# A change to a kernel

A Trainium2 kernel in raw Bass. Each change is traced through the code before it is run; then its result is given, and at the end why.

## The inputs

From the reference program:

~~~python
D_MODEL = 1024
BATCH = 1
SEQ = 256
DEPTH = 2
CHUNK = 64
PLE_DIM = 256
EPS = 1e-6
NEG_INF = -1e30
RET_HEADS = 4
RET_QK_DIM = 64
RET_V_DIM = 128
RET_ROPE_THETA = 10000.0
CA_HEADS = 8
CA_HEAD_DIM = 64
CA_BACK_CHUNKS = 8
CA_MAX_REL = 128
SW_Q_HEADS = 16
SW_KV_HEADS = 2
SW_HEAD_DIM = 64
SW_WINDOW = 128
SW_BACK_CHUNKS = SW_WINDOW // CHUNK - 1
ROPE_THETA = 500000.0
ROPE_DIM = SW_HEAD_DIM // 4
MOE_GROUPS = 4
MOE_EXPERTS_PER_GROUP = 4
MOE_TOP_K = 2
MOE_D_FF = 512
N_EVEN = (DEPTH + 1) // 2
N_ODD = DEPTH // 2
EVEN_IN_WIDTH = 2 * RET_HEADS * RET_QK_DIM + 2 * RET_HEADS * RET_V_DIM + 3 * CA_HEADS * CA_HEAD_DIM
EVEN_MIX_WIDTH = RET_HEADS * RET_V_DIM + CA_HEADS * CA_HEAD_DIM
ODD_IN_WIDTH = (SW_Q_HEADS + 2 * SW_KV_HEADS) * SW_HEAD_DIM
ODD_MIX_WIDTH = SW_Q_HEADS * SW_HEAD_DIM
kernel_name = "hybrid_streaming_retention_chunkattn_swa_hmoe"
~~~

The reference program's inputs, by name, type and shape:

~~~text
x: float32 [1, 256, 1024]
p: float32 [2, 1, 256, 256]
norm_mix: float32 [2, 1024]
norm_ffn: float32 [2, 1024]
norm_ple: float32 [2, 1024]
final_norm: float32 [1024]
even_w_in: float32 [1, 1024, 3072]
even_ret_gn: float32 [1, 512]
even_rel_bias: float32 [1, 8, 257]
even_w_out: float32 [1, 1024, 1024]
odd_w_qkv: float32 [1, 1024, 1280]
odd_b_qkv: float32 [1, 1280]
odd_sinks: float32 [1, 16]
odd_w_out: float32 [1, 1024, 1024]
odd_b_out: float32 [1, 1024]
moe_w_group: float32 [2, 1024, 4]
moe_b_group: float32 [2, 4]
moe_w_router: float32 [2, 1024, 4, 4]
moe_b_router: float32 [2, 4, 4]
moe_w_gate: float32 [2, 4, 4, 1024, 512]
moe_w_up: float32 [2, 4, 4, 1024, 512]
moe_w_down: float32 [2, 4, 4, 512, 1024]
ple_w_proj: float32 [2, 256, 1024]
ple_w_gate: float32 [2, 1024, 1024]
~~~

## The kernel

This version passes the check below. Parts that the changes do not touch are left out, as marked.

~~~python
from contextlib import ExitStack
import numpy as np
import concourse.bass as bass
from concourse import mybir
F32 = mybir.dt.float32
F32R = mybir.dt.float32r
I32 = mybir.dt.int32
ALU = mybir.AluOpType
ACT = mybir.ActivationFunctionType
AX = mybir.AxisListType
P = 128
D = 1024
KD = D // P
SEQ = 256
TT = SEQ // P
# ... lines 16 to 20 left out
HD = 64
# ... lines 22 to 26 left out
NE = G * E
FF = 512
KF = FF // P
PD = 256
BLK = 64
SLOTS = 2 * SEQ
LAST = SLOTS - BLK
# ... lines 34 to 50 left out
def place_units():
    slot, before, landed, second = {}, {}, {}, {}
    last, firsts, seconds = {}, [0] * NSLOT, [0] * NSLOT
    def place(n, s):
# ... lines 55 to 58 left out
        if any(u0 <= n < u0 + 3 * NE for u0 in (U_MOE0, U_MOE1)) and not in_one(n):
            seconds[s] += 16
            second[n] = seconds[s]
# ... lines 62 to 65 left out
    for u0, after, slots in ((U_MOE0, U_GATE0, BETWEEN_SLOTS), (U_MOE1, U_GATE1, END_SLOTS)):
        for q, n in enumerate(n for n in expert_units(u0) if n not in OUTSIDE):
            place(n, MOE_SLOTS[q % NSLOT])
        for n, s in enumerate(slots):
            place(after + n, s)
    return slot, before, landed, second
# ... lines 72 to 75 left out
def constants():
# ... lines 77 to 85 left out
        half = dim // 2
# ... lines 87 to 94 left out
    c[:, C_PM] = i % BLK
# ... lines 96 to 98 left out
    for n, h in enumerate((0, 2, 1, 3)):
# ... lines 100 to 108 left out
    return bass.AP(skewed.tensor, P - 1, [[REL_W - 1, P], [P * REL_W, CH], [1, 2 * P]])
def head0(g, i):
    return g + 2 * i if g < 2 else g % 2 + 2 * (2 * ((g - 2) // 2) + i)
def probs_bank(g):
    return 6 if g % 2 == 0 else (0 if g == 1 else 2)
def odd_group(n):
    t, j = divmod(n, 4)
    g, par = divmod(j, 2)
    return t, g, [8 * g + par + 2 * i for i in range(4)]
OV_STEPS = {"products": ["gate_up", "turned", "y", "scattered"],
            "copies": ["rows", "tanh", "y_out"],
            "vectors": ["spread", "gates", "ag", "act", "first_onehots", "onehots", "hidden", "y_low"]}
def ov_count(b, step):
    name = next(n for n in OV_STEPS if step in OV_STEPS[n])
# ... lines 123 to 128 stand in the diff
    return 2 * (1 - t) + half
def gate_bank(t, half):
    return (4, 0)[t] + half
LAST_PIECES = ((gate_bank(1, 1), 512, 768), (5, 768, 896), (6, 896, D))
def build(nc, x, p, norm_mix, norm_ffn, norm_ple, final_norm, even_w_in, even_ret_gn, even_rel_bias, even_w_out,
          odd_w_qkv, odd_b_qkv, odd_sinks, odd_w_out, odd_b_out, moe_w_group, moe_b_group, moe_w_router,
          moe_b_router, moe_w_gate, moe_w_up, moe_w_down, ple_w_proj, ple_w_gate, const, decay, flip, out, rel_rows):
    wg_d = moe_w_gate.rearrange("l g e d f -> (l g e) d f")
    wu_d = moe_w_up.rearrange("l g e d f -> (l g e) d f")
    wd_d = moe_w_down.rearrange("l g e f d -> (l g e) f d")
    with ExitStack() as ctx:
        def sb(name, shape, dt=F32):
            return ctx.enter_context(nc.sbuf_tensor(name, shape, dt))
        named = {}
        def sem(name):
            if name not in named:
                named[name] = ctx.enter_context(nc.semaphore(name))
            return named[name]
        W = sb("weights", [P, NSLOT, UN])
        H = sb("residual", [P, TT, D])
        XB = sb("normalised", [P, 2 * TT * D])
        C = sb("constants", [P, C_N])
        NW = sb("norm_weights", [P, 6, KD])
        GN = sb("ret_gn", [P, 4])
        WRP = sb("router_weights", [P, 2 * KD * 20 + 12])
        WR = WRP[:, 0:2 * KD * 20].rearrange("p (l k n) -> p l k n", l=2, k=KD)
# ... lines 155 to 167 left out
        YS = sb("expert_outputs", [P, 2, FF], F32R)
        ACTO = sb("hidden_turned_odd", [P, KF, BLK])[:, :, :]
        ACTT = (sb("hidden_turned", [P, KF, BLK])[:, :, :], ACTO)
        SPREAD = sb("spread_gates", [P, 2 * SEQ])[:, :]
        PTMP = SPREAD[:, 0:SEQ]
        PT2 = sb("scatter_onehots", [P, 2, SEQ], F32R)
        TH, US = (sb(name, [P, 256])[:, :] for name in ("gate_tanh", "hidden"))
        AG = C[:, C_COSR:C_COSR + 256]
        PHT = sb("gather_onehots", [P, TT, SLOTS], F32R)
        YSPLIT = (YS, PHT)
        HALVES = (slice(0, BLK), slice(BLK, P))
        with nc.sbuf_tensor("ple_weights_first", [P, D], F32) as WP0:
            pass
        XE = sb("expert_rows", [P, 2, KD, BLK])
        XO = XE[:, 0, :, :]
# ... lines 183 to 191 left out
        SM = RT[:, 80:144].rearrange("p (n h) -> p n h", n=4)
        ES = RT[:, 144:176].rearrange("p (t h) -> p t h", t=TT)
        B = [ctx.enter_context(nc.psum_tensor(f"bank{n}", [P, 512], F32)) for n in range(8)]
        XT = XB[:, TT * D:2 * TT * D].rearrange("p (k s) -> p k s", k=KD)
# ... lines 196 to 239 left out
        XS = XB[:, 0:KD * SLOTS].rearrange("p (k s) -> p k s", k=KD)
# ... lines 241 to 243 left out
        PH = PHT[:, :, :]
        HSP = [HL[:, part] for part in range(2)]
# ... lines 246 to 257 left out
        def tok(t):
            return slice(t * P, (t + 1) * P)
# ... lines 260 to 265 left out
        def used(n):
            for l, u0 in ((0, U_MOE0), (1, U_MOE1)):
                if u0 <= n < u0 + 3 * NE:
                    e, m = divmod(n - u0, 3)
                    return "y_ready" if m == 2 else "gate_up_ready", NE * l + e + 1
# ... lines 271 to 294 left out
        def _(sp):
# ... lines 296 to 304 left out
            def cols(n, w, a, width=512):
                put(n, unit(n)[:, 0:KD * width].rearrange("p (k n) -> p k n", k=KD),
                    w[:, a:a + width].rearrange("(p k) n -> p k n", p=P))
            def rows(n, w, a):
                put(n, unit(n).rearrange("p (k n) -> p k n", k=KD), w[:, a:a + 512].rearrange("(k p) n -> p k n", p=P))
# ... lines 310 to 316 left out
            def experts(l, u0):
# ... lines 318 to 325 left out
                def half_reusable(n, half):
# ... lines 327 to 332 left out
                    else:
                        l0, e0, m0 = before[0]
                        done = ("y_halves", "y_ready") if m0 == 2 else ("gate_up_halves", "gate_up_ready")
# ... lines 336 to 398 left out
                with sp.If(novf > 0):
                    sp.wait_ge(sem("y_ready"), NE * (l + 1))
                    sp.wait_ge(sem("gate_up_ready"), NE * (l + 1))
# ... lines 402 to 407 left out
                    sp.wait_ge(sem("moe_ready"), 2 * l + 2)
            sp.dma_start(H[:, 0, :], x[0, 0:P, :]).then_inc(sem("x0_landed"), 16)
            order = [0, 512, 1536, 2048, 2560, 1024]
            for quarter in range(4):
                if quarter == 2:
                    sp.dma_start(H[:, 1, :], x[0, P:SEQ, :]).then_inc(sem("x1_landed"), 16)
                sp.dma_start(unit(U_IN).rearrange("p (k n) -> p k n", k=KD)[:, 2 * quarter:2 * quarter + 2, :],
# ... lines 415 to 421 left out
            rows(U_OUT0, even_w_out[0], 0)
            rows(U_OUT0 + 1, even_w_out[0], 512)
            experts(0, U_MOE0)
            def ple(l, gate, halves):
# ... lines 426 to 429 left out
                put(halves, unit(halves)[:, 0:2 * D], side_product[l].rearrange("p t n -> p (t n)"))
            ple(0, U_GATE0, U_HALVES0)
            sp.dma_start(unit(U_HALVES0)[:, 2 * D:4 * D].rearrange("p (k n) -> p k n", k=KD),
# ... lines 433 to 435 left out
            rows(U_OUT1, odd_w_out[0], 0)
            rows(U_OUT1 + 1, odd_w_out[0], 512)
# ... lines 438 to 440 left out
            sp.dma_start(out[0, tok(0), :], OUTB[:, 0, :]).then_inc(sem("stored"), 16)
            sp.wait_ge(sem("out_ready"), 2)
            sp.dma_start(out[0, tok(1), 384:D], OUTB[:, 1, 384:D]).then_inc(sem("stored"), 16)
            sp.wait_ge(sem("stored"), 48)
        @block.gpsimd
        def _(pool):
# ... lines 447 to 460 left out
            for n, w in enumerate((norm_mix, norm_ffn, norm_ple)):
                for l in range(2):
                    if n + l > 0:
                        pool.dma_start(NW[:, 3 * l + n, :], w[l].rearrange("(p k) -> p k", p=P)).then_inc(small, 16)
# ... lines 465 to 479 left out
            def experts(l):
# ... lines 481 to 485 left out
                pool.wait_ge(sem("moe_ready"), 2 * (l + 1))
# ... lines 487 to 505 left out
        def _(pe):
            def transposes(kn, t, banks):
# ... lines 508 to 513 left out
                for half in range(2):
                    for kk in range(4):
                        mm = pe.transpose(B[banks[half]][:, tok(kk)], H[:, t, 4 * half + kk:D:KD], ident)
# ... lines 517 to 520 left out
            def project_part(n, t, bank, half, done, steps=(0, 4), width=512, first=0):
# ... lines 522 to 524 left out
                w = unit(n)[:, first:first + KD * width].rearrange("p (k n) -> p k n", k=KD)
                ks = range(4 * half, 4 * half + 4)
                for k in ks[steps[0]:steps[1]]:
                    mm = pe.matmul(B[bank][:, 0:width], XT[:, k, tok(t)], w[:, k, :], start=(k == 0), stop=(k == KD - 1))
# ... lines 529 to 533 left out
            def first_quarter(quarter):
                pe.wait_ge(first_unit_landed(quarter), 16)
                w = unit(U_IN).rearrange("p (k n) -> p k n", k=KD)
                for k in range(2 * quarter, 2 * quarter + 2):
                    mm = pe.matmul(B[0][:, :], XT[:, k, tok(0)], w[:, k, :], start=(k == 0), stop=(k == KD - 1))
# ... lines 539 to 545 left out
            def turned_unit(u, pair):
                if pair == 0:
                    s, v = landed(U_IN + u)
                    pe.wait_ge(s, v)
                pe.wait_ge(sem("in_by_act" if pair else "in_by_dve"), u - 1)
                w = unit(U_IN + u).rearrange("p (k n) -> p k n", k=KD)
                for c in range(2):
                    for k in range(KD):
                        mm = pe.matmul(B[2 * (u % 2) + pair][:, c * SEQ:(c + 1) * SEQ], w[:, k, tok(2 * pair + c)],
                                       XT[:, k, :], start=(k == 0), stop=(k == KD - 1))
                mm.then_inc(sem("in_ready"), 1)
            def rstd_row():
                for t in range(TT):
                    mm = pe.matmul(B[4][:, tok(t)], rstd(0, t).to_broadcast([P, P]), ident, start=True, stop=True)
# ... lines 560 to 567 left out
            def turn_rows(src, t, bank, name):
                for c in range(4):
                    mm = pe.transpose(B[bank][:, tok(c)], src[:, t, c * P:(c + 1) * P], ident)
# ... lines 571 to 592 left out
            def values0(g):
# ... lines 594 to 598 left out
                for i in range(len(heads)):
                    for n in range(kt):
                        for m in (g, g + 1):
                            h = head0(m, i)
                            mm = pe.matmul(B[7][64 * (h % 2):64 * (h % 2) + 64, tok(h // 2)], AV[:, n, h * HD:(h + 1) * HD],
# ... lines 604 to 622 left out
            def retention_values():
# ... lines 624 to 626 left out
                for t in range(TT):
                    for n in range(RH):
                        h = (0, 2, 1, 3)[n]
                        dst, v = B[6 + t][:, h * RV:(h + 1) * RV], slice(h * RV, (h + 1) * RV)
                        mm = pe.matmul(dst, RP0[:, n, tok(t)], RVV[:, 0, v], start=True, stop=(t == 0))
# ... lines 632 to 696 left out
            def experts(l, u0):
                kn, out, done = 3 * l + 1, (U_OUT0, U_OUT1)[l], f"out{l}_ready"
                def logits(t, half):
                    pe.wait_ge(sem("xT_by_act" if half else "xT_by_dve"), 2 * kn + t + 1)
                    for k in range(4 * half, 4 * half + 4):
                        a, q = 20 * (KD * l + k), slice(32 * (k % 4), 32 * (k % 4) + 32)
                        mm = pe.matmul(B[0][q, tok(t)], WRP[:, a:a + 32], XT[:, k, tok(t)], start=(half == 0), stop=(half == 1))
                    if half == 1:
                        mm.then_inc(sem("logit_parts"), 1)
                def whole_logits(t):
                    pe.wait_ge(sem("logits_moved"), 2 * l + t + 1)
                    pe.matmul(B[0][:, SEQ + 20 * t:SEQ + 20 * t + 20], LSB[:, tok(t)], C[:, C_SEL:C_SEL + 20],
# ... lines 709 to 715 left out
                def side_part(t, half, k):
                    mm = pe.matmul(B[4 + 2 * t + half][:, :], PINT[:, k, tok(t)], WPL[k][:, half * 512:(half + 1) * 512],
# ... lines 718 to 753 left out
                pe.wait_ge(sem("chosen"), 3 * l + 3)
                pe.matmul(B[1][:, 0:3 * NE].rearrange("p (n e) -> p n e", n=3), one,
                          SUMS1.unsqueeze(1).to_broadcast([P, 3, NE]), start=False, stop=True).then_inc(sem("ranks_ready"), 1)
                side_part(1, 0, 1)
                side_part(1, 1, 0)
                side_part(1, 1, 1)
                def gathered_part(k, t):
                    for part in range(2):
                        mm = pe.matmul(B[rows_bank(k)][:, :], HSP[part][:, t, k:D:KD], PH[:, t, :], start=(t + part == 0),
                                       stop=(t + part == TT))
                    if t == 1:
                        mm.then_inc(sem("rows_ready"), 1)
                def gathered_first(t):
                    pe.wait_ge(sem("onehots_ready"), 2 * l + t + 1)
# ... lines 768 to 780 stand in the diff
                    pe.wait_ge(sem("rows_by_act"), 4 * (l + 1))
                    pe.wait_ge(sem("rows_by_dve"), 4 * (l + 1))
                    for c in range(4):
                        pe.matmul(B[4][:, tok(c)], RT[:, 404 + c:405 + c].to_broadcast([P, P]), ident, start=True, stop=True)
# ... lines 785 to 792 stand in the diff
                            a = k * FF + j * (FF // 2)
                            mm = pe.matmul(bank[j * BLK:(j + 1) * BLK, :].rearrange("p (m f) -> p m f", m=2), rows[:, k, :],
                                           W[:, slots, a:a + FF // 2], start=(k == 0), stop=(k == KD - 1))
                        if k == KD // 2 - 1 and halves is not None:
                            mm.then_inc(halves, 1)
                    return mm
                def turned_back():
                    for c in range(2):
                        mm = pe.transpose(B[6][:, c * P:(c + 1) * P], US[:, c:2 * P:2], ident)
                    return mm
                def down(bank, hid, rows, second, halves):
                    for f in range(KF):
                        if f == KF // 2:
                            second()
                        for half in range(2):
                            mm = pe.matmul(bank[half * BLK:(half + 1) * BLK, :], hid[:, 2 * (f % 2) + f // 2, :],
                                           rows(f)[:, half * 512:(half + 1) * 512], start=(f == 0), stop=(f == KF - 1))
                        if f == KF // 2 - 1 and halves is not None:
                            mm.then_inc(halves, 1)
                    return mm
                def open_sums(t):
                    for half in range(2):
                        r = slice(64 * half, 64 * half + 64)
                        mm = pe.matmul(B[sum_bank(t, half)][:, :], ZERO[r, 0:1].to_broadcast([64, P]), ZERO[r, 0:1].to_broadcast([64, 512]),
                                       start=True, stop=False)
                    mm.then_inc(sem("sums_open"), 1)
                def scatter_half(par, t, half, stop=False):
                    return pe.matmul(B[sum_bank(t, half)][:, :], PT2[:, par, tok(t)], YSPLIT[half][:, par, :],
                                     start=False, stop=stop)
                def scatter(par, t):
                    scatter_half(par, t, 0)
                    return scatter_half(par, t, 1)
# ... lines 825 to 828 left out
                def pair(n):
                    return slice(SLOT[n], SLOT[n + 1] + 1, SLOT[n + 1] - SLOT[n])
# ... lines 831 to 851 left out
                def scattered(e):
                    pe.wait_ge(sem("pt2_ready"), NE * l + e - 1)
                    pe.wait_ge(sem("ys_low_ready"), 2 * (NE * l + e - 1))
# ... lines 855 to 858 left out
                def step(e):
                    def v(after=0):
                        return NE * l + e + after
                    if 2 <= e < NE:
# ... lines 863 to 867 left out
                        gate_up(B[gu_bank(e)], XE[:, e % 2], pair(n), lambda: second_half(e, n), sem("gate_up_halves"))\
                            .then_inc(sem("gate_up_ready"), 1)
# ... lines 870 to 873 left out
                    if e >= 1:
                        n = u0 + 3 * (e - 1) + 2
                        if n in OUTSIDE:
                            pe.wait_ge(sem("down2_landed"), 16 * (l + 1))
                        else:
                            wait_unit(n)
                        pe.wait_ge(sem("actt_ready"), v())
                        if v() >= 2 and e < NE:
                            pe.wait_ge(sem("ys_low_ready"), 2 * v(-1))
                        def second():
                            if e == NE - 1:
                                turned(NE)
                            if n in OUTSIDE:
                                pe.wait_ge(sem("down2_rest_landed"), 32 * (l + 1))
                            else:
                                wait_second(n)
# ... lines 890 to 905 stand in the diff
                    gate_up(B[gu_bank(e)], XE[:, e], pair(n), lambda: wait_second(n, n + 1), None, (1,))\
# ... lines 907 to 920 stand in the diff
                spread()
                other_rows(1)
                for e in range(1, NE + 1):
                    step(e)
                pe.wait_ge(sem("table_ready"), 2 * l + 2)
                novf = pe.value_load(TBL[0:1, 16:17], min_val=0, max_val=MAXOV - 1)
                with pe.If(novf > 0):
                    pe.wait_ge(sem("ys_low_ready"), 2 * NE * (l + 1))
                    pe.drain().then_inc(ov_sem(l, "used"), 1)
                    with pe.Fori(0, novf) as b:
                        pe.wait_ge(ov_sem(l, "landed"), b * 48 + 48)
                        ov_wait(pe, l, b, "rows")
                        gate_up(B[4], XO, slice(0, 2), lambda: None, None).then_inc(ov_sem(l, "products"), 1)
                        ov_wait(pe, l, b, "act")
                        pe.matmul(B[7][:, :], PT2[:, 1, 0:P], YS[:, 1, :], start=True, stop=True)
                        turned_back().then_inc(ov_sem(l, "products"), 1)
                        ov_wait(pe, l, b, "hidden")
                        down(B[7], ACTT[0], lambda f: W[:, 2, f * D:(f + 1) * D], lambda: None, None).then_inc(ov_sem(l, "products"), 1)
                        ov_wait(pe, l, b, "y_low")
                        ov_wait(pe, l, b, "onehots")
                        scatter(0, 0)
# ... lines 942 to 953 stand in the diff
                    pe.wait_ge(sem("xT_by_act" if half else "xT_by_dve"), 2 * kn + t + 1)
                    project_part(gate + n, t, gate_bank(t, n), half, "pg_ready")
                transposes(kn, 0, (gate_bank(0, 0), gate_bank(0, 1)))
                gate_part(0, 0, 0)
                transposes(kn, 1, (gate_bank(1, 0), gate_bank(1, 1)))
                gate_part(0, 0, 1)
                project_rows(gate + 1, 0, gate_bank(0, 1), "pg_ready")
                xt_ready(kn, 1)
                project_rows(gate, 1, gate_bank(1, 0), "pg_ready")
                if l == 0:
                    transposes(3, 0, (6, 7))
                if l == 0:
                    project_rows(gate + 1, 1, gate_bank(1, 1), "pg_ready")
                else:
                    s, v = landed(gate + 1)
                    pe.wait_ge(s, v)
                    w = unit(gate + 1).rearrange("p (k n) -> p k n", k=KD)
                    for bank, a, b in LAST_PIECES:
                        if bank == 5:
                            pe.wait_ge(sem("pg_tanh"), 6)
                        for k in range(KD):
                            mm = pe.matmul(B[bank][:, 0:b - a], XT[:, k, tok(1)], w[:, k, a - 512:b - 512],
                                           start=(k == 0), stop=(k == KD - 1))
# ... lines 977 to 979 left out
            def turn_q(t, half, bank):
                pe.wait_ge(sem("q1_rotated"), 3 * t + 2 + half)
                for c in range(4):
                    mm = pe.transpose(B[bank][:, tok(c)], Q1[:, t, (4 * half + c) * P:(4 * half + c + 1) * P], ident)
                mm.then_inc(sem("q1_turned"), 1)
            def turn_k(t, bank):
                pe.wait_ge(sem("q1_rotated"), 3 * t + 1)
                for g in range(SKV):
                    mm = pe.transpose(B[bank][:, tok(g)], KDUP[:, t, g].rearrange("p r n -> p (r n)"), ident)
                mm.then_inc(sem("k1_turned"), 1)
            def scores1(n):
# ... lines 991 to 996 left out
                for i, even_head in enumerate(even_heads):
                    c = even_head // 2
                    for par in range(2):
                        r, bank = slice(64 * par, 64 * par + 64), B[4 + par]
                        if t == 0:
                            mm = pe.matmul(bank[:, tok(i)], Q1T[r, c, 0:P], K1T[r, g, 0:P], start=True, stop=True)
                        else:
                            pe.matmul(bank[0:64, tok(i)], Q1T[r, c, P:P + 64], K1M[r, g, :], start=True, stop=True)
                            mm = pe.matmul(bank[64:P, tok(i)], Q1T[r, c, P + 64:SEQ], K1T[r, g, P:SEQ], start=True, stop=True)
                        if i == 3:
                            mm.then_inc(sem("s1_ready"), 1)
            def probs1(n):
# ... lines 1009 to 1011 left out
                for i in range(4):
                    mm = pe.transpose(B[2 + n % 2][:, tok(i)], SC1[n % 2][:, tok(i)], ident)
# ... lines 1014 to 1082 left out
        def _(act):
# ... lines 1084 to 1091 left out
            def xt_evac(kn, t, bank):
                act.wait_ge(sem("hT_ready"), 2 * (2 * kn + t) + 2)
                for kk in range(4):
                    i = act.activation(XT[:, 4 + kk, tok(t)], B[bank][:, tok(kk)], ACT.Copy, scale=NW[:, kn, 4 + kk:5 + kk])
                i.then_inc(sem("xT_by_act"), 1)
            def copy(dst, src):
                return act.activation(dst, src, ACT.Copy)
            act.dma_start(NW[:, 0, :], norm_mix[0].rearrange("(p k) -> p k", p=P)).then_inc(sem("first_norm_landed"), 16)
            act.dma_start(REL[:, 0:257], even_rel_bias[0]).then_inc(sem("rel_moved"), 16)
            act.wait_ge(sem("start_set"), 1)
            copy(SC0[1][:, 0:1], SC0[0][:, 0:1])
# ... lines 1103 to 1110 left out
            def in_evac(u):
                act.wait_ge(sem("rstd_ready"), 2)
                act.wait_ge(sem("in_ready"), 2 * u + 2)
                act.activation(dst[u][:, 1, :], B[2 * (u % 2) + 1][:, :], ACT.Copy, scale=rstd(0, 1)).then_inc(sem("in_by_act"), 1)
# ... lines 1115 to 1125 left out
            def pt_evac0(g):
# ... lines 1127 to 1129 left out
                copy(PT0[g % 2][:, :], B[probs_bank(g)][:, :]).then_inc(sem("pt0_copied"), 1)
            def rg_tanh(t):
                act.wait_ge(sem("in_ready"), 10 + t + 1)
                act.wait_ge(sem("start_set"), 5)
                act.activation(THR[:, t, :], B[2 + t][:, :], ACT.Tanh, scale=HR0[:, t:t + 1]).then_inc(sem("rg_tanh"), 1)
            def mix_evac0(t):
                act.wait_ge(sem("pv0_ready"), 2 + 4 * t)
                copy(XT[:, 4:8, tok(t)], quad(B[7])).then_inc(sem("mix0T_by_act"), 1)
# ... lines 1138 to 1140 left out
            copy(RT4[:, 2:4, :].rearrange("p c s -> p (c s)"), B[5][:, :]).then_inc(sem("rqkT_by_act"), 1)
            act.wait_ge(sem("in_ready"), 6)
            copy(AQT[:, 2:4, :].rearrange("p c s -> p (c s)"), B[1][:, :]).then_inc(sem("in_by_act"), 1)
# ... lines 1144 to 1160 left out
            def experts(l, u0):
                kn = 3 * l + 1
                for t in range(TT):
# ... lines 1164 to 1167 left out
                    act.activation(HSP[0][:, t, :], H[:, t, :], ACT.Copy, scale=rstd(kn, t)).then_inc(sem("hs_high"), 1)
                    if t == 0:
                        act.wait_ge(sem("pT_ready"), l + 1)
                        copy(PINT.rearrange("p k s -> p (k s)"), B[1][:, :]).then_inc(sem("pT_copied"), 1)
                for t in range(TT):
                    for half in range(2):
                        act.wait_ge(sem("side_ready"), 4 * l + 2 * t + half + 1)
                        copy(SIDE[t][half], B[4 + 2 * t + half][:, :]).then_inc(sem("side_copied"), 1)
                def rows(e, off=None, part=slice(0, KD), done="xe_ready"):
                    if off is None:
                        off = act.value_load(TBL[0:1, e:e + 1], min_val=0, max_val=LAST)
                    if NE * l + e >= 2:
                        act.wait_ge(sem("gate_up_ready"), NE * l + e - 1)
                    copy(XE[:, e % 2, part], XS[:, part, bass.ds(off, BLK)]).then_inc(sem(done), 1)
                def seed(t):
# ... lines 1183 to 1202 stand in the diff
                        act.activation(RT[:, 20:28], RT[:, 20:28], ACT.Exp).then_inc(sem("g_exp"), 1)
                        act.wait_ge(sem("second_below_first"), l + 1)
                        act.activation(RT[:, 84:86], RT[:, 84:86], ACT.Exp).then_inc(sem("second_exp"), 1)
                        seed(0)
                act.wait_ge(sem("srow_ready"), l + 1)
                copy(SROW.rearrange("p c s -> p (c s)"), B[4][:, :])
                act.activation(WROW.rearrange("p c s -> p (c s)"), B[7][:, :], ACT.Copy, scale=0.5).then_inc(sem("srow_copied"), 1)
                def step(e):
                    v = NE * l + e
                    if e < NE:
                        act.wait_ge(sem("gate_up_ready"), v + 1)
                        if v >= 1:
                            act.wait_ge(sem("ag_ready"), v)
                        act.activation(TH, B[gu_bank(e)][:, 0:256], ACT.Tanh, scale=0.5).then_inc(sem("th_ready"), 1)
                    if e < NE - 2:
                        rows(e + 2)
                    if 1 <= e <= NE:
# ... lines 1220 to 1227 stand in the diff
                novf = act.value_load(TBL[0:1, 16:17], min_val=0, max_val=MAXOV - 1)
                with act.If(novf > 0):
                    act.wait_ge(sem("sc_done"), (NE - 1) * (l + 1))
                    with act.Fori(0, novf) as b:
                        off = act.value_load(TBL[0:1, bass.ds(b + 17, 1)], min_val=0, max_val=LAST)
                        act.wait_ge(ov_sem(l, "used"), b + 1)
                        copy(XO, XS[:, :, bass.ds(off, BLK)]).then_inc(ov_sem(l, "copies"), 1)
                        ov_wait(act, l, b, "gate_up")
                        act.activation(TH, B[4][:, 0:256], ACT.Tanh, scale=0.5).then_inc(ov_sem(l, "copies"), 1)
                        ov_wait(act, l, b, "y")
                        copy(YS[HALVES[0], 0, :], B[7][HALVES[0], :])
                        copy(PHT[HALVES[1], 0, :], B[7][HALVES[1], :]).then_inc(ov_sem(l, "copies"), 1)
            def summed_rows(l, t):
                act.wait_ge(sem("moe_ready"), 2 * l + t + 1)
                copy(H[:, t, 512:D], B[sum_bank(t, 1)][:, :]).then_inc(sem("sums_by_act"), 1)
# ... lines 1243 to 1247 left out
            def gate_tanh(l, t, half):
                act.wait_ge(sem("rstd_ready"), 2 * (3 * l + 2) + t + 1)
                act.wait_ge(sem("pg_ready"), 4 * l + 2 * t + half + 1)
                act.activation(THG[:, t, half * 512:(half + 1) * 512], B[gate_bank(t, half)][:, :], ACT.Tanh,
                               scale=rstd(3 * l + 2, t)).then_inc(sem("pg_tanh"), 1)
# ... lines 1253 to 1265 left out
            def q_evac(t, bank):
                act.wait_ge(sem("q1_turned"), 2 * t + 2)
                copy(Q1T[:, 4:8, tok(t)], quad(B[bank])).then_inc(sem("q1T_by_act"), 1)
            def exps1(n):
# ... lines 1270 to 1273 left out
                for i, h in enumerate(heads):
                    act.activation(SC1[n % 2][:, tok(i)], B[4 + n % 2][:, tok(i)], ACT.Exp, bias=SM[:, t, h:h + 1],
                                   scale=HD ** -0.5, accum_out=SM[:, 2 + t, h:h + 1]).then_inc(sem("s1_exp"), 1)
# ... lines 1277 to 1279 left out
            def pt_evac1(n):
# ... lines 1281 to 1283 left out
                copy(PT1[n % 2], B[2 + n % 2][:, :]).then_inc(sem("pt1_copied"), 1)
            def mix_evac(t):
                act.wait_ge(sem("pv1_ready"), 3 * t + 1)
                copy(XT[:, 4 * t:4 * t + 4, tok(t)], quad(B[7 * t])).then_inc(sem(f"mix1T_half{t}"), 1)
# ... lines 1288 to 1316 left out
            def last_tanh(c):
                bank, a, b = LAST_PIECES[c]
                act.wait_ge(sem("pg_ready"), 8 + c)
                act.activation(THG[:, 1, a:b], B[bank][:, 0:b - a], ACT.Tanh, scale=rstd(5, 1)).then_inc(sem("pg_tanh"), 1)
# ... lines 1321 to 1331 left out
            act.activation(OUTB[:, 1, 0:384], OUTB[:, 1, 0:384], ACT.Copy, scale=rstd(6, 1)).then_inc(sem("out_by_act"), 1)
            act.wait_ge(sem("out_by_act"), 1)
            act.dma_start(out[0, tok(1), 0:384], OUTB[:, 1, 0:384]).then_inc(sem("stored"), 16)
        @block.vector
        def _(dve):
# ... lines 1337 to 1346 left out
            def xt_evac(kn, t, bank):
                dve.wait_ge(sem("hT_ready"), 2 * (2 * kn + t) + 1)
                dve.tensor_tensor(XT[:, 0:4, tok(t)], quad(B[bank]), NW[:, kn, 0:4].unsqueeze(2).to_broadcast([P, 4, P]),
# ... lines 1350 to 1353 left out
            def summed_rows(t):
                dve.tensor_copy(H[:, t, 0:512], B[sum_bank(t, 0)][:, :]).then_inc(sem("h_updates"), 2)
# ... lines 1356 to 1370 left out
            dve.memset(WRP[:, 2 * KD * 20:], 0.0).then_inc(sem("start_set"), 1)
            dve.tensor_scalar(ZERO[:, :], C[:, C_ONE:C_ONE + 1], 0.0, None, ALU.mult).then_inc(sem("start_set"), 1)
            dst = {0: STG[0], 1: RVV, 4: AV}
            def keys_evac(pair):
                dve.wait_ge(sem("in_ready"), 7 + pair)
                dve.wait_ge(sem("rqk_turned"), 3)
                dve.tensor_tensor(AKT[:, 2 * pair:2 * pair + 2, :], B[2 + pair][:, :].rearrange("p (c s) -> p c s", c=2),
# ... lines 1378 to 1427 left out
            def ret_evac(t):
                dve.wait_ge(sem("ret_turned"), t + 1)
                dve.tensor_tensor(XT[:, 0:4, tok(t)], quad(B[1 + 2 * t]), GN[:, 0:4].unsqueeze(2).to_broadcast([P, 4, P]),
# ... lines 1431 to 1466 left out
            for t in range(TT):
                for h in range(RH):
                    c = slice(h * RV, (h + 1) * RV)
                    i = dve.tensor_scalar(RET[:, t, c], B[6 + t][:, c], BNA[:, t, h, 0:1], BNR[:, 4 * t + h:4 * t + h + 1],
                                          ALU.subtract, ALU.mult)
# ... lines 1472 to 1494 left out
            def experts(l, u0):
                kn = 3 * l + 1
                def rows_low(t, a=0, b=KD):
                    cols = lambda ap: ap.rearrange("p (m k) -> p m k", k=KD)[:, :, a:b]
                    dve.wait_ge(sem("hs_high"), 2 * l + t + 1)
                    dve.scalar_tensor_tensor(out=cols(HSP[1][:, t, :]), in0=cols(H[:, t, :]), scalar=rstd(kn, t),
                                             in1=cols(HSP[0][:, t, :].bitcast(F32)), op0=ALU.mult, op1=ALU.subtract)\
                        .then_inc(sem("hs_low"), 1)
                def logits_moved(t):
                    dve.wait_ge(sem("logit_parts"), 2 * l + t + 1)
                    dve.tensor_copy(LSB[:, tok(t)], B[0][:, tok(t)]).then_inc(sem("logits_moved"), 1)
# ... lines 1506 to 1574 left out
                dve.wait_ge(sem("ranks_ready"), l + 1)
                slots = B[1][:, 0:2 * NE].rearrange("p (t e) -> p t e", t=TT).unsqueeze(1).to_broadcast([P, 2, TT, NE])
                both = lambda a: RT[:, a:a + 64].rearrange("p (r t e) -> p r t e", r=2, t=TT)
                dve.tensor_tensor(both(244), both(180), slots, ALU.mult)
                then(dve.tensor_copy(OFF, B[1][:, 2 * NE:3 * NE]))
                then(dve.tensor_reduce(RT[:, 404:408], RT[:, 244:308].rearrange("p (n e) -> p n e", n=4), AX.X, ALU.add))
                dve.wait_ge(sem("iota_ready"), 2 * (l + 1))
                for t in range(TT):
                    then(dve.tensor_scalar(TMP[:, t, :], IOTA, S2[:, t, :], None, ALU.is_equal))
                    dve.scalar_tensor_tensor(out=PH[:, t, :], in0=IOTA, scalar=S1[:, t, :], in1=TMP[:, t, :],
                                             op0=ALU.is_equal, op1=ALU.add).then_inc(sem("onehots_ready"), 1)
                one = slice(0, 1)
                dve.memset(CI[:, NE - 1:NE], float(SLOTS))
                dve.tensor_copy(CI[:, 0:NE - 1], OFF[:, 1:NE])
                then(dve.tensor_scalar(OFW, OFF, float(LAST), None, ALU.min))
# ... lines 1590 to 1596 stand in the diff
                rows_evac(3)
                then(dve.tensor_reduce(GX, LG, AX.X, ALU.max))
                dve.tensor_tensor(GB, LG, wide(GX, 4), ALU.subtract).then_inc(sem("g_below_max"), 1)
                then(dve.tensor_tensor(SLT, O1, LE, ALU.mult))
                then(dve.tensor_reduce(M1, SLT, AX.X, ALU.add))
                then(dve.tensor_tensor(SLT, O2, LE, ALU.mult))
                then(dve.tensor_reduce(M2, SLT, AX.X, ALU.add))
                dve.tensor_tensor(SEC, M2, M1, ALU.subtract).then_inc(sem("second_below_first"), 1)
                dve.wait_ge(sem("g_exp"), l + 1)
                then(dve.tensor_reduce(GS, GB, AX.X, ALU.add))
                then(dve.reciprocal(GWT, GS))
                dve.wait_ge(sem("second_exp"), l + 1)
                then(dve.tensor_scalar(W1, SEC, 1.0, None, ALU.add))
                then(dve.reciprocal(W1, W1))
                then(dve.tensor_tensor(W1, W1, GWT, ALU.mult))
                dve.tensor_tensor(W2, W1, SEC, ALU.mult).then_inc(sem("gates_ready"), 1)
                def row_slots(oc, start, first, end, valid, tmp):
# ... lines 1614 to 1618 left out
                    then(dve.tensor_scalar(oc, oc, 1.0, None, ALU.subtract))
                row_slots(OC, OFW, OFF, CI, MK, MK2)
                def hidden_turned(par, done):
                    dve.tensor_copy(ACTT[par].rearrange("p f s -> p (f s)"), B[6][:, 0:KF * BLK]).then_inc(done, 1)
# ... lines 1623 to 1633 left out
                def onehots(par, col, done, first=None):
                    stepped(dve.tensor_scalar(PTMP, SROW[:, 0, :], col, None, ALU.is_equal), first)
                    dve.scalar_tensor_tensor(out=PT2[:, par, :], in0=SROW[:, 1, :], scalar=col, in1=PTMP,
# ... lines 1637 to 1640 left out
                def low_part(bank, par, half):
                    high, low = HALVES[half], HALVES[1 - half]
                    return dve.tensor_tensor(YSPLIT[half][low, par, :], bank[high, :], YSPLIT[half][high, par, :].bitcast(F32),
                                             ALU.subtract)
                def low_parts(bank, e):
                    for half in range(2):
                        dve.wait_ge(sem("ys_ready"), 2 * (NE * l + e) + half + 1)
                        low_part(bank, e % 2, half).then_inc(sem("ys_low_ready"), 1)
                rows_evac(5)
                dve.wait_ge(sem("side_second_stored"), 32 * (l + 1))
                rows_evac(7)
                dve.wait_ge(sem("srow_copied"), l + 1)
                slot_gates(0, OC[:, 0:1])
                def step(e):
                    v = NE * l + e
                    if 2 <= e < NE:
                        low_parts(B[7], e - 2)
# ... lines 1658 to 1665 left out
                    if e < NE:
                        gu = B[gu_bank(e)]
# ... lines 1668 to 1684 left out
                then(dve.tensor_tensor(CNT, CI, OFF, ALU.subtract))
                then(dve.tensor_scalar(NBK, CNT, float(BLK), None, ALU.is_gt))
                for n in range(2, SEQ // BLK):
                    then(dve.scalar_tensor_tensor(out=NBK, in0=CNT, scalar=float(n * BLK), in1=NBK,
                                                  op0=ALU.is_gt, op1=ALU.add))
                then(dve.tensor_tensor_scan(NI, ones, NBK, 0.0, ALU.mult, ALU.add))
                then(dve.tensor_tensor(NBK, NI, NBK, ALU.subtract))
# ... lines 1692 to 1694 left out
                then(dve.tensor_tensor(grid, valid, experts, ALU.mult))
                then(dve.tensor_reduce(OVE, grid, AX.X, ALU.add))
                then(dve.tensor_tensor(grid, valid, wide_e(CI), ALU.mult))
                then(dve.tensor_reduce(OVR, grid, AX.X, ALU.add))
                then(dve.tensor_tensor(grid, blocks, wide_e(NBK), ALU.subtract))
                then(dve.scalar_tensor_tensor(out=grid, in0=grid, scalar=float(BLK), in1=wide_e(OFF),
                                              op0=ALU.mult, op1=ALU.add))
                then(dve.tensor_tensor(grid, grid, valid, ALU.mult))
                then(dve.tensor_reduce(OVO, grid, AX.X, ALU.add))
                then(dve.tensor_scalar(OVO, OVO, float(BLK), None, ALU.add))
                then(dve.tensor_scalar(OVW, OVO, float(LAST), None, ALU.min))
                dve.tensor_copy(TBL[0:1, 16:17], NI[one, NE - 1:NE])
                dve.tensor_copy(TBL[0:1, 17:17 + MAXOV], OVW[one])
                dve.tensor_copy(TBL[0:1, 17 + MAXOV:17 + 2 * MAXOV], OVE[one]).then_inc(sem("table_ready"), 1)
# ... lines 1709 to 1716 stand in the diff
                    dve.wait_ge(sem("sc_done"), (NE - 1) * (l + 1))
                    with dve.Fori(0, novf) as b:
                        vector = lambda step: (ov_sem(l, "vectors"), ov_count(b, step)[1])
                        slot_gates(0, OC2[:, bass.ds(b, 1)], vector("spread"), vector("gates"))
                        ov_wait(dve, l, b, "tanh")
                        dve.scalar_tensor_tensor(out=AG, in0=TH, scalar=1.0, in1=B[4][:, 0:256], op0=ALU.add, op1=ALU.mult)\
                            .then_inc(ov_sem(l, "vectors"), 1)
                        ov_wait(dve, l, b, "ag")
                        hidden_rows(0, B[4], ov_sem(l, "vectors"))
                        onehots(0, OC2[:, bass.ds(b, 1)], ov_sem(l, "vectors"), vector("first_onehots"))
                        ov_wait(dve, l, b, "turned")
                        hidden_turned(0, ov_sem(l, "vectors"))
                        ov_wait(dve, l, b, "onehots")
                        ov_wait(dve, l, b, "y_out")
# ... lines 1731 to 1733 left out
                dve.wait_ge(sem("moe_ready"), 2 * l + 1)
                summed_rows(0)
                dve.wait_ge(sem("moe_ready"), 2 * l + 2)
# ... lines 1737 to 1770 left out
            def rotate(t, part):
                dve.wait_ge(sem("qkv_added"), 3 * t + part + 1)
                a, n, h0 = ((KV[:, t, 0:128], SKV, SH), (Q1[:, t, 0:512], 8, 0), (Q1[:, t, 512:1024], 8, 8))[part]
# ... lines 1774 to 1782 left out
                if part == 0:
# ... lines 1784 to 1787 left out
            def turned_q(t, bank):
                dve.wait_ge(sem("q1_turned"), 2 * t + 1)
                dve.tensor_copy(Q1T[:, 0:4, tok(t)], quad(B[bank])).then_inc(sem("q1T_by_dve"), 1)
            def turned_k(t, bank):
# ... lines 1792 to 1795 left out
                dve.tensor_copy(K1T[:, :, tok(t)], kt).then_inc(sem("k1T_copied"), 1)
# ... lines 1797 to 1821 left out
            def mix_evac(t):
                half = 1 - t
                dve.wait_ge(sem("pv1_ready"), 2 + t)
                dve.tensor_copy(XT[:, 4 * half:4 * half + 4, tok(t)], quad(B[6 * t + half])).then_inc(sem(f"mix1T_half{half}"), 1)
# ... lines 1826 to 1884 left out
            for c, (_, a, b) in enumerate(LAST_PIECES):
# ... lines 1886 to 1922 left out
~~~

## The check

Each version is built for the chip and then run in the instruction-level simulator with its race detector on. The run must end, and the outputs must be finite and agree with the reference within bounds. A version can fail by a data race, a semaphore race, a deadlock, NaN or inf, wrong values, a read of memory that it has not written, or a refusal by the build. The simulator fills memory that was never written with NaN and refuses most reads of bytes that still belong to an earlier tile. The race detector takes semaphore waits and drains, with what follows from them, as order. Queue order serves between TensorE's matmuls and transposes, except in the row-tile case below; on another engine it does not order a compute instruction's write after an earlier compute instruction's read, whatever the distance. It also counts as data races, when nothing orders them, two engines on one PSUM bank and 32-partition quadrant, reads included; two matmuls from different row tiles of one tiling mode into one bank and quadrant; and two Pool instructions in which different Q7 cores both read or both write the same 16 partitions, the cores being counted from each operand's start partition. A wait on an engine's compute instruction covers its earlier compute instructions. Most reads of SBUF or PSUM bytes last written under another tensor's name are refused, padding included.

## Change 1, to the kernel above

~~~diff
--- before.py
+++ after.py
@@ -123,6 +123,7 @@
     return name, b * len(OV_STEPS[name]) + (OV_STEPS[name].index(step) + 1)
 def gu_bank(e):
     return 6 - e if e < 2 else 4 + e % 2
+GATHERED = (0, 1, 2, 3, 4, 5, 7, 6)
 def rows_bank(k):
     return (0, 1, 2, 3, 4, 5, 4, 7)[k]
 def sum_bank(t, half):
@@ -768,13 +769,13 @@
                     pe.wait_ge(sem("hs_low"), 3 * l + 1 + t)
                     for k in range(4):
                         gathered_part(k, t)
-                def gathered(k):
+                def gathered(k, ts=(0, 1)):
                     pe.wait_ge(sem("hs_low"), 3 * l + 3)
                     if k == 6:
                         pe.wait_ge(sem("rows_by_act"), 4 * l + 3)
                     else:
                         pe.wait_ge(sem("side_copied"), 4 * l + (1, 2, None, 4)[k - 4])
-                    for t in range(TT):
+                    for t in ts:
                         gathered_part(k, t)
                 def spread():
                     pe.wait_ge(sem("gates_ready"), l + 1)
@@ -785,8 +786,10 @@
                     for c in range(4):
                         mm = pe.matmul(B[7][:, tok(c)], RT[:, 86 + c:87 + c].to_broadcast([P, P]), ident, start=True, stop=True)
                     mm.then_inc(sem("srow_ready"), 1)
-                def gate_up(bank, rows, slots, second, halves, parts=(0, 1)):
+                def gate_up(bank, rows, slots, second, halves, parts=(0, 1), middle=(None, None)):
                     for k in range(4 * parts[0], 4 * parts[-1] + 4):
+                        if k == middle[0]:
+                            middle[1]()
                         if k == KD // 2:
                             second()
                         for j in range(2):
@@ -890,16 +893,19 @@
                         down(B[7 if e < NE else 4], ACTT[(e - 1) % 2], down_rows(n), second, sem("y_halves")).then_inc(sem("y_ready"), 1)
                     if e == NE:
                         scattered(e)
-                def first_rows(e):
+                def first_rows(e, middle=(None, None)):
                     n = u0 + 3 * e
-                    pe.wait_ge(sem("xe_first"), 2 * l + e + 1)
+                    if e == 0:
+                        pe.wait_ge(sem("first_block"), 4 * (l + 1))
+                    else:
+                        pe.wait_ge(sem("xe_first"), l + 1)
                     if e == 0:
                         pe.wait_ge(sem("side_copied"), 4 * l + 3)
                     else:
                         pe.wait_ge(sem("rows_by_dve"), 4 * l + 3)
                     wait_unit(n)
                     wait_unit(n + 1)
-                    gate_up(B[gu_bank(e)], XE[:, e], pair(n), None, sem("gate_up_halves"), (0,))
+                    gate_up(B[gu_bank(e)], XE[:, e], pair(n), None, sem("gate_up_halves"), (0,), middle)
                 def other_rows(e):
                     n = u0 + 3 * e
                     pe.wait_ge(sem("xe_ready"), NE * l + e + 1)
@@ -907,14 +913,15 @@
                         .then_inc(sem("gate_up_ready"), 1)
                 gathered_first(0)
                 gathered_first(1)
-                for k in range(4, 6):
-                    gathered(k)
-                pe.wait_ge(sem("rows_by_act"), 4 * l + 2)
-                pe.wait_ge(sem("rows_by_dve"), 4 * l + 2)
-                open_sums(0)
-                first_rows(0)
+                def first_sums():
+                    pe.wait_ge(sem("rows_by_act"), 4 * l + 2)
+                    pe.wait_ge(sem("rows_by_dve"), 4 * l + 2)
+                    open_sums(0)
+                gathered(4, (0,))
+                first_rows(0, (2, first_sums))
                 open_sums(1)
-                for k in range(6, KD):
+                gathered(4, (1,))
+                for k in (5, 7, 6):
                     gathered(k)
                 first_rows(1)
                 other_rows(0)
@@ -942,12 +949,13 @@
                         scatter(0, 1).then_inc(ov_sem(l, "products"), 1)
                         pe.drain().then_inc(ov_sem(l, "used"), 1)
                 pe.wait_ge(sem("pt2_ready"), NE * (l + 1))
-                for half in range(2):
-                    pe.wait_ge(sem("ys_low_ready"), 2 * NE * (l + 1) - 1 + half)
-                    for t in range(TT):
-                        mm = scatter_half(1, t, half, stop=True)
-                        if half == 1:
-                            mm.then_inc(sem("moe_ready"), 1)
+                for t in range(TT):
+                    for part, ready in enumerate(("ys_ready", "ys_low_ready")):
+                        pe.wait_ge(sem(ready), 2 * NE * (l + 1))
+                        for r, half in zip(HALVES, range(2)):
+                            mm = pe.matmul(B[sum_bank(t, half)][:, :], PT2[r, 1, tok(t)], YSPLIT[part][r, 1, :],
+                                           start=False, stop=part == 1)
+                    mm.then_inc(sem("moe_ready"), 1)
             def ple(l, gate, halves):
                 kn = 3 * l + 2
                 def gate_part(n, t, half):
@@ -1183,20 +1191,28 @@
                     act.wait_ge(sem("sums_open"), 2 * l + t + 1)
                     for half in range(2):
                         copy(B[sum_bank(t, half)][:, :], H[:, t, half * 512:(half + 1) * 512]).then_inc(sem("seeded"), 1)
+                def first_block(k):
+                    act.wait_ge(sem("rows_ready"), 8 * l + k + 1)
+                    act.activation(XE[:, 0, k], B[rows_bank(k)][:, 0:BLK], ACT.Copy, scale=NW[:, kn, k:k + 1])\
+                        .then_inc(sem("first_block"), 1)
                 def rows_evac(k):
-                    act.wait_ge(sem("rows_ready"), 8 * l + k + 1)
+                    act.wait_ge(sem("rows_ready"), 8 * l + GATHERED.index(k) + 1)
                     act.activation(XS[:, k, :], B[rows_bank(k)][:, :], ACT.Copy, scale=NW[:, kn, k:k + 1]).then_inc(sem("rows_by_act"), 1)
                 act.wait_ge(sem("table_ready"), 2 * l + 1)
                 offs = [act.value_load(TBL[0:1, e:e + 1], min_val=0, max_val=LAST) for e in range(2)]
+                if l == 1:
+                    act.wait_ge(sem("gate_up_ready"), NE * l - 1)
+                for k in range(4):
+                    first_block(k)
                 act.wait_ge(sem("side_first_stored"), 16 * (l + 1))
                 for half in range(2):
-                    rows_evac(4 * half)
                     if half == 1:
                         seed(1)
+                    rows_evac(4 * half)
                     rows_evac(4 * half + 2)
                     act.wait_ge(sem("rows_by_act"), 4 * l + 2 * half + 2)
                     act.wait_ge(sem("rows_by_dve"), 4 * l + 2 * half + 2)
-                    for e in range(2):
+                    for e in range(1 - half, 2):
                         rows(e, offs[e], slice(4 * half, 4 * half + 4), ("xe_first", "xe_ready")[half])
                     if half == 0:
                         act.wait_ge(sem("g_below_max"), l + 1)
@@ -1220,8 +1236,11 @@
                         act.wait_ge(sem("y_ready"), v)
                         if e >= 3:
                             act.wait_ge(sem("sc_done"), (NE - 1) * l + e - 2)
-                        for half, r in enumerate(HALVES):
-                            copy(YSPLIT[half][r, (e - 1) % 2, :], B[7 if e < NE else 4][r, :]).then_inc(sem("ys_ready"), 1)
+                        if e < NE:
+                            for half, r in enumerate(HALVES):
+                                copy(YSPLIT[half][r, (e - 1) % 2, :], B[7][r, :]).then_inc(sem("ys_ready"), 1)
+                        else:
+                            copy(YS[:, 1, :], B[4][:, :]).then_inc(sem("ys_ready"), 2)
                 for e in range(NE + 1):
                     step(e)
                 act.wait_ge(sem("table_ready"), 2 * l + 2)
@@ -1590,7 +1609,7 @@
                 dve.tensor_copy(TBL[0:1, 0:NE], OFW[one]).then_inc(sem("table_ready"), 1)
                 rows_low(1, 4, KD)
                 def rows_evac(k):
-                    dve.wait_ge(sem("rows_ready"), 8 * l + k + 1)
+                    dve.wait_ge(sem("rows_ready"), 8 * l + GATHERED.index(k) + 1)
                     dve.tensor_scalar(XS[:, k, :], B[rows_bank(k)][:, :], NW[:, kn, k:k + 1], None, ALU.mult).then_inc(sem("rows_by_dve"), 1)
                 dve.wait_ge(sem("side_first_stored"), 16 * (l + 1))
                 rows_evac(1)
@@ -1709,8 +1728,9 @@
                 row_slots(OC2, OVW, OVO, OVR, OVO, OVR)
                 for e in range(6, NE + 1):
                     step(e)
-                for e in (NE - 2, NE - 1):
-                    low_parts(B[7 if e < NE - 1 else 4], e)
+                low_parts(B[7], NE - 2)
+                dve.wait_ge(sem("ys_ready"), 2 * NE * (l + 1))
+                dve.tensor_tensor(PHT[:, 1, :], B[4][:, :], YS[:, 1, :].bitcast(F32), ALU.subtract).then_inc(sem("ys_low_ready"), 2)
                 dve.wait_ge(sem("table_ready"), 2 * l + 2)
                 novf = dve.value_load(TBL[0:1, 16:17], min_val=0, max_val=MAXOV - 1)
                 with dve.If(novf > 0):
~~~

### Trace

1. The hunks in the diff's order.
 - `GATHERED` is a new order of row blocks: 0, 1, 2, 3, 4, 5, 7, 6.
 - `gathered` takes a list of `t`. `gate_up` takes `middle`, a callback at one `k`.
 - `first_rows(0)` waits on a new semaphore `first_block`, and `first_rows(1)` on `xe_first` at `l + 1`. The PE order of block 4, the opening of the sums and blocks 5, 7, 6 changes.
 - The last scatter is split by `HALVES` into 64-row matmuls, with `ys_ready` and `ys_low_ready`.
 - ACT gains `first_block(k)`, which reads banks 0 to 3, columns 0:64, into `XE[:, 0, k]`. `seed(1)` moves ahead of `rows_evac(4)`, and `rows` for e = 0 is dropped from the first half.
 - ACT's last copy of `B[4]` goes whole into `YS[:, 1, :]`, with an increment of 2.
 - The `rows_evac` counts on ACT and DVE use `GATHERED.index(k)`.
 - DVE's last low part becomes one full subtract into `PHT[:, 1, :]`.

2. Counts of `rows_ready`, l = 0. `gathered_first(1)` brings it to 4 by blocks 0..3. Then `gathered(4, (1,))` gives 5, block 5 gives 6, block 7 gives 7 and block 6 gives 8. The waits are `GATHERED.index(k) + 1`: block 4 at 5, block 5 at 6, block 7 at 7, block 6 at 8. At l = 1 each is 8 more. These agree.

3. Does `gathered(6)` still reach bank 4 only after block 4 left it? `rows_bank(4)` and `rows_bank(6)` are both 4. It waits `rows_by_act` at `4 * l + 3`; ACT's evacuations run 0, 2, 4, 6, so 3 is block 4. Closed. `gathered(7)` waits `side_copied` 4, the evacuation of side (1, 1) from bank 7. `gathered(4, (0,))` waits `side_copied` 1, which is side (0, 0) in bank 4.

4. Can the new order deadlock? PE at `first_rows(0)` needs `first_block` 4. ACT issues those after `table_ready` and `rows_ready` 1..4, all earlier on PE. At k = 2, `first_sums` needs `rows_by_act` 2 and `rows_by_dve` 2, which need only `rows_ready` up to 4 and `side_first_stored`. ACT's `seed(0)` needs `sums_open` 1, which follows. `seed(1)` needs `sums_open` 2, which PE gives by `open_sums(1)` before `gathered(4, (1,))`. `rows_evac(4)` after it needs `rows_ready` 5. No cycle appears in the printed lines.

5. Does the interleaved `open_sums(0)` disturb the open group in bank 6? `gu_bank(0)` is 6, and `sum_bank(0, half)` is 2 and 3. The banks differ, and the Trainium skill's page on PSUM confines the clearing of written-bits to the output's bank. Closed. Blocks 0..3 have been evacuated from banks 2 and 3 by the two waits.

6. `XE[:, 0, 0:4]` for expert 0. Its offset is that of the first expert, so columns 0:64 of each gathered bank should be the ones `rows(0, offs[0], ...)` copied. `xe_first` now rises once a layer, and the wait is `l + 1`. At l = 1, `gate_up_ready` at 15 covers expert 14, the last reader of `XE[:, 0]` outside the overflow loop, whose `gate_up` ACT waits for inside that loop. The second half still writes `XE[:, 0, 4:8]` by `xe_ready`. These hold.

7. Who else touches banks 0 to 3 while ACT runs `first_block`? ACT reads `B[rows_bank(k)][:, 0:BLK]` for k = 0, 1, 2, 3, hence banks 0, 1, 2, 3 on all 128 partitions. DVE runs `rows_evac(1)` and `rows_evac(3)`, reading banks 1 and 3 on all 128 partitions. Before the change ACT touched only banks 0 and 2 of these. The question is whether `first_block(1)` and DVE's `rows_evac(1)` are ordered.

8. DVE after ACT? The DVE lines before its read are `dve.wait_ge(sem("side_first_stored"), 16 * (l + 1))` and `rows_ready` at 2. `rows_ready` is PE's and says nothing of `first_block`. `side_first_stored` marks a store of the side product, whose data ACT copied under `side_copied` 1 and 2, ahead of `first_block` in ACT's program. The storing lines are left out, but none can name `first_block`, since that semaphore is new and the diff leaves those lines alone. Every wait on `first_block` in the diff is PE's, in `first_rows(0)`, and no DVE wait before `rows_evac(1)` depends on what PE does after it: `rows_ready` 2 comes earlier, from `gathered_first(1)`.

9. ACT after DVE? ACT waits `table_ready` at `2 * l + 1`, raised by DVE at the copy into `TBL`, ahead of `rows_low(1, 4, KD)` and `rows_evac(1)`. It waits `rows_ready` at 2 for k = 1. It waits for `rows_by_dve` only later, after its own `rows_evac(2)`. So nothing orders this side either.

10. Both instructions become ready at `rows_ready` 2 or soon after, on bank 1, quadrants 0..3. The same holds for `first_block(3)` against `rows_evac(3)` on bank 3. The Trainium skill's page on PSUM says ScalarE and VectorE reads of one bank × quadrant collide too, reads against reads included, and the check counts that as a data race.

11. The remaining places. The last scatter: `YS[:, 1]` now holds the high part of both halves and `PHT[:, 1]` the low part. Rows 0:64 go to `sum_bank(t, 0)` and rows 64:128 to `sum_bank(t, 1)`, so the two row tiles use separate banks. DVE's subtract waits `ys_ready` 32 at l = 0: two per expert for 15 experts, plus 2. It takes one PSUM input, `B[4]`, and one SBUF input, and `ys_low_ready` rises by 2. PE waits `ys_ready` and `ys_low_ready` at 32. These agree.

12. Weighing: counts, banks for the sums, the scatter and the progress of the queues close. Steps 7 to 10 leave ACT and DVE reading banks 1 and 3 with no order in either direction, in both layers and independent of the schedule. No earlier failure, such as a build refusal, shows in the printed lines. The forecast is a data race on a PSUM bank, at the first layer's `first_block(1)` or `first_block(3)`.

Verdict before the run: it fails with a data race (chance of passing: 5 in 100).

### Result

The version failed with a data race.

~~~text
PsumBankConflict: PSUM bank conflict (core 0): Activation READ(bank1) and the earlier DVE READ(bank1) both use PSUM bank 1, partitions 0-31, and nothing orders them: the earlier instruction is DVE instruction #138 and engine Activation is only synchronized with DVE instructions through #136.
Prior Instruction I-4671 : DVE TensorScalarPtr wait:S[rows_ready]>=2 out=[dt.float32@normalised_set+512:[[4096, 128], [1, 512]]] in=[dt.float32@bank1_set:[[512, 128], [1, 512]], dt.float32@norm_weights_set+9:[[48, 128], [1, 1]]] op0=AluOpType.mult reverse0=False op1=AluOpType.bypass reverse1=False apply_transpose=False is_tensor_scalar_addr=False is_scalar_tensor_tensor=False is_tensor_tensor_scan=False negate_second_output=False  update:S[rows_by_dve]++1
Current Instruction I-3318 : ACT Activation wait:S[rows_ready]>=2 out=[dt.float32@expert_rows_set+64:[[1024, 128], [1, 64]]] in=[dt.float32@bank1_set:[[512, 128], [1, 64]], 0, dt.float32@norm_weights_set+9:[[48, 128], [1, 1]], 0] func=ActivationFunctionType.Copy  update:S[first_block]++1
~~~

## Trying a fix

Steps 7 to 10 found this. The ACT read of bank1 is `first_block(1)`; the earlier DVE read, #138, is `rows_evac(1)`, and ACT knows DVE only through #136. The same slip on bank 3, `first_block(3)` against `rows_evac(3)`, is mended too. A DVE wait on `first_block` supplies the order.

~~~diff
--- before.py
+++ after.py
@@ -1611,4 +1611,6 @@
                 def rows_evac(k):
                     dve.wait_ge(sem("rows_ready"), 8 * l + GATHERED.index(k) + 1)
+                    if k < 4:
+                        dve.wait_ge(sem("first_block"), 4 * l + k + 1)
                     dve.tensor_scalar(XS[:, k, :], B[rows_bank(k)][:, :], NW[:, kn, k:k + 1], None, ALU.mult).then_inc(sem("rows_by_dve"), 1)
                 dve.wait_ge(sem("side_first_stored"), 16 * (l + 1))
~~~

DVE reads bank 1 only at `first_block` 4 * l + 2 and bank 3 at 4 * l + 4, after ACT's reads there. ACT issues `first_block` before any wait on `rows_by_dve`, and the table it needs comes earlier on DVE, so no cycle appears. All increments are ACT's in order, so later ones are safe. What remains is a fault the first one hid, likely an early write of `XE` or the split last scatter. Chance of passing: 80 in 100.

The patched version passed the check.

The run confirms that the added wait orders both bank pairs and leaves no fault for the check; it was not run on a chip. The patch cures the fault and keeps the whole change. DVE's evacuation of bank 1 now follows `first_block(1)`, and that of bank 3 follows `first_block(3)`; the first may still run beside ACT's copies from banks 2 and 3. The forecast's "before any wait on `rows_by_dve`" holds only within a layer. The hidden fault it feared did not show.

## Why change 1 failed

The deciding rule, that two engines on one PSUM bank and quadrant must be ordered, reads included, stands in the check and on the Trainium skill's PSUM page. Before the change ACT evacuated banks 0 and 2 and DVE banks 1 and 3, and ACT's `seed` waited on `sums_open`, which PE raised after both engines' evacuations. A chip would be harmed if the reads overlap: colliding readers mostly get wrong data.

The trace in hindsight. Steps 7 to 10 decided it, and hold in the conflict they name. Four side remarks are wrong as written. In step 7 ACT kept to banks 0 and 2 only in its evacuations, since `seed` already wrote banks 0 to 3. In step 5 only blocks 2 and 3 lay in banks 2 and 3. In step 4 `table_ready` is raised by DVE, not by PE. Step 4 also says that `rows_by_act` 2 and `rows_by_dve` 2 need only `rows_ready` and `side_first_stored`; ACT's part also stands behind its waits on `table_ready` and, at l = 1, on `gate_up_ready` at 15, neither of which needs PE to pass `first_sums`. Step 8 rested partly on left-out lines, the store behind `side_first_stored`; the message shows DVE's read coming before ACT's, which bears out that these lines do not hold DVE back until ACT has read. The failing run left the scatter and subtract of step 11 unsettled; the patched version keeps those lines and passes. The conflict on bank 3 was not reported separately.

To carry over. When a change adds a read of a PSUM bank on another engine than the one that already evacuates it, check that something orders the two accesses, by a wait between the two engines or by a chain of waits through others, since two reads of one bank and quadrant also collide and a shared wait on the producer does not order them.
